# A change to a kernel

A Trainium2 kernel in Tile. Each change is traced through the code before it is run; then its result is given, and at the end why.

## The inputs

From the reference program:

~~~python
D_MODEL = 1024
BATCH = 1
SEQ = 1024
DEPTH = 2
GRID_W = 64
CTX_LEN = 256
N_MIXERS = 2
N_RWKV = (DEPTH + 1) // 2
N_ATTN = DEPTH // 2
RWKV_HEAD = 64
RWKV_HEADS = D_MODEL // RWKV_HEAD
DECAY_LORA = 64
AAA_LORA = 64
GATE_LORA = 128
GN_EPS = 64e-5
ATTN_HEAD = 64
ATTN_HEADS = D_MODEL // ATTN_HEAD
KV_HEADS = 4
KV_GROUP = ATTN_HEADS // KV_HEADS
Q_BLOCK = 128
ROPE_THETA = 10000.0
D_FF = 4 * D_MODEL
NORM_EPS = 1e-6
kernel_name = "hybrid_rwkv7_gqa_dit_block"
_drawn_inputs = setup_inputs
def setup_inputs(seed: int = 0) -> dict:
    key = jax.random.key(seed)
    ks = iter(jax.random.split(key, 48))
    D = D_MODEL
    nrm = lambda shape, std: jax.random.normal(next(ks), shape, jnp.float32) * std
    uni = lambda shape, lo, hi: jax.random.uniform(next(ks), shape, jnp.float32, lo, hi)
    qkv_w = (ATTN_HEADS + 2 * KV_HEADS) * ATTN_HEAD
    return {
        "x": nrm((BATCH, SEQ, D), 1.0),
        "c": nrm((BATCH, D), 1.0),
        "ctx": nrm((BATCH, CTX_LEN, D), 1.0),
        "c_ctx": nrm((D,), 1.0),
        "w_mod": nrm((DEPTH, D, 6 * D), 0.5 * D ** -0.5),
        "b_mod": nrm((DEPTH, 6 * D), 0.01),
        "norm_mix": 1.0 + nrm((DEPTH, D), 0.05),
        "norm_mlp": 1.0 + nrm((DEPTH, D), 0.05),
        "mlp_w1": nrm((DEPTH, D, D_FF), D ** -0.5),
        "mlp_w2": nrm((DEPTH, D_FF, D), D_FF ** -0.5),
        "rwkv_mu": uni((N_RWKV, 6, D), 0.0, 1.0),
        "rwkv_wr": nrm((N_RWKV, D, D), D ** -0.5),
        "rwkv_wk": nrm((N_RWKV, D, D), D ** -0.5),
        "rwkv_wv": nrm((N_RWKV, D, D), D ** -0.5),
        "rwkv_wo": nrm((N_RWKV, D, D), D ** -0.5),
        "rwkv_w0": uni((N_RWKV, 2, D), -4.0, 1.0),
        "rwkv_w1": nrm((N_RWKV, 2, D, DECAY_LORA), D ** -0.5),
        "rwkv_w2": nrm((N_RWKV, 2, DECAY_LORA, D), 0.5 * DECAY_LORA ** -0.5),
        "rwkv_a0": nrm((N_RWKV, 2, D), 0.1),
        "rwkv_a1": nrm((N_RWKV, 2, D, AAA_LORA), D ** -0.5),
        "rwkv_a2": nrm((N_RWKV, 2, AAA_LORA, D), 0.5 * AAA_LORA ** -0.5),
        "rwkv_g1": nrm((N_RWKV, D, GATE_LORA), D ** -0.5),
        "rwkv_g2": nrm((N_RWKV, GATE_LORA, D), GATE_LORA ** -0.5),
        "rwkv_k_k": 0.85 + nrm((N_RWKV, D), 0.05),
        "rwkv_k_a": 1.0 + nrm((N_RWKV, D), 0.05),
        "rwkv_r_k": nrm((N_RWKV, RWKV_HEADS, RWKV_HEAD), 0.1),
        "rwkv_ln_w": 1.0 + nrm((N_RWKV, D), 0.05),
        "rwkv_ln_b": nrm((N_RWKV, D), 0.01),
        "attn_wqkv": nrm((N_ATTN, D, qkv_w), D ** -0.5),
        "attn_q_norm": 1.0 + nrm((N_ATTN, ATTN_HEAD), 0.05),
        "attn_k_norm": 1.0 + nrm((N_ATTN, ATTN_HEAD), 0.05),
        "attn_wo": nrm((N_ATTN, ATTN_HEADS * ATTN_HEAD, D), (ATTN_HEADS * ATTN_HEAD) ** -0.5),
        "final_norm": 1.0 + nrm((D,), 0.05),
    }
def setup_inputs(seed=0):
    import zlib
    import numpy as np
    out = dict(_drawn_inputs(seed))
    spreads = {}
    factors = {'ctx': 2.69,
     'norm_mix': 3.235,
     'rwkv_w1': 5.583,
     'rwkv_w2': 5.604,
     'rwkv_a0': 7.787,
     'rwkv_k_k': 200.0,
     'rwkv_k_a': 4.688,
     'rwkv_ln_w': 34.191,
     'rwkv_ln_b': 200.0,
     'attn_q_norm': 48.557,
     'attn_k_norm': 40.773,
     'norm_mlp': 8.0}
    for name, (base, spread) in spreads.items():
        noise = np.random.default_rng([zlib.crc32(name.encode()), seed]).standard_normal(out[name].shape)
        drawn = base * np.exp(spread * noise) if base else spread * noise
        out[name] = __import__('jax').numpy.asarray(drawn.astype(out[name].dtype))
    for name, factor in factors.items():
        out[name] = (out[name] * factor).astype(out[name].dtype)
    return out
~~~

## The kernel

This version passes the check below. Parts that the changes do not touch are left out, as marked.

~~~python
import collections
import itertools
from contextlib import ExitStack
import numpy as np
import concourse.bass as bass
import concourse.tile as tile
from concourse import mybir
F32 = mybir.dt.float32
F32R = mybir.dt.float32r
AF = mybir.ActivationFunctionType
ALU = mybir.AluOpType
AX = mybir.AxisListType
PSUM = bass.MemoryType.PSUM
DRAM = bass.MemoryType.DRAM
D = 1024
KT = 8
NL = 1024
NX = 256
NT = NL + NX
FF = 4096
H = 64
TB = [(0, 512), (512, 512), (1024, 256)]
PB = 256
NC = PB // 32
# ... lines 25 to 32 left out
def layout(i):
# ... lines 34 to 59 left out
    ln = np.asarray(i["rwkv_ln_w"])[0].reshape(4, 2, 2, H)
# ... lines 61 to 100 left out
class K:
    def __init__(self, tc, I, O, ctx, dbg):
        self.tc, self.nc, self.I, self.O, self.ctx, self.dbg = tc, tc.nc, I, O, ctx, dbg
        self.const = ctx.enter_context(tc.tile_pool(name="const", reuse_waits="tile", bufs=1))
        self.dram = ctx.enter_context(tc.tile_pool(name="dram", reuse_waits="tile", bufs=1, space=DRAM))
        self.c, self.S, self.tables = {}, {}, None
# ... lines 107 to 118 left out
    def order(self, late, early):
        self.tc.add_manual_dep(late.ins, early.ins.name, mybir.DependencyInfo(mybir.DependencyClass.NoSync, mybir.DependencyReason.DATA), reason="order")
# ... lines 121 to 151 left out
def mod_part(k, l, c, pool, psum, tag, halves=None):
    nc, W, M = k.nc, 512, 4
    ps = psum.tile([128, 512], F32, name="ps_mod", tag=tag)
    for half in range(2):
        if halves:
            ws = [halves.tile([128, NT], F32, name="wmod", tag=t)[:, :2 * W].rearrange("p (k w) -> p k w", k=2) for t in ("hid_h", "hid_l")]
        else:
            ws = [pool.tile([128, 4, W], F32, name="wmod", tag="wmod")]
# ... lines 160 to 162 left out
        for _ in range(4):
# ... lines 164 to 168 left out
    ps = psum.tile([128, 512], F32, name="ps_mod", tag=tag)
# ... lines 170 to 174 left out
def drain(*gens):
    for g in gens:
        for _ in g:
            pass
def weave(main, n, *tracks):
    state = [[0, *t, *(0, n)[len(t) - 2:]] for t in tracks]
    for i, _ in enumerate(main):
        for t in state:
            while i >= t[3] and t[0] < t[1] * (i + 1 - t[3]) / (t[4] - t[3]):
                t[0] += 1
                next(t[2], None)
    drain(*(t[2] for t in state))
def _chain(gens):
    for g in gens:
        yield from g
# ... lines 190 to 199 left out
    nc.scalar.activation(y, y, AF.Exp, scale=-0.5)
# ... lines 201 to 204 left out
def load_w(k, pools, src, n, eng="gpsimd"):
# ... lines 206 to 217 left out
        ps = psum.tile([128, 512], F32, name="ps_pj", tag=tag)
# ... lines 219 to 229 left out
def project_wide(k, ws, xs, psum, blocks, tag="pj"):
    nc = k.nc
    out = [[(t0, n, psum.tile([128, 512], F32, name="ps_pj", tag=tag)) for t0, n in blocks] for _ in ws]
    for kt in range(KT):
        xh, xl = xs[kt]
        sl = slice(kt * 128, kt * 128 + 128)
        for (hi, lo), parts in zip(ws, out):
# ... lines 237 to 240 left out
def mix(k, h, ct, j, out, t0=0, n=NT, pool=False):
# ... lines 242 to 245 left out
    else:
        nc.scalar.activation(out[:, :n], h[:, t0:t0 + n], AF.Copy, scale=om)
    e = min(t0 + n, NL)
    if t0 < NL:
        rows = lambda a, b: a[:, b:b + e - t0].rearrange("p (r c) -> p r c", c=64)
        kind = ct // 2
        if kind == 0:
            o, i = rows(out, 0)[:, :, 1:], rows(h, t0)[:, :, :63]
        elif kind == 1:
            o, i = rows(out, 0)[:, :, :63], rows(h, t0)[:, :, 1:]
# ... lines 256 to 258 left out
        else:
            b = min(e, NL - 64)
            o, i = out[:, 0:b - t0], h[:, t0 + 64:b + 64]
        nc.vector.scalar_tensor_tensor(o, i, mu, o, ALU.mult, ALU.add)
    if t0 + n > NL:
        if ct < 4:
            o, i = out[:, NL + 1 - t0:NT - t0], h[:, NL:NT - 1]
        else:
            o, i = out[:, NL - t0:NT - 1 - t0], h[:, NL + 1:NT]
        nc.vector.scalar_tensor_tensor(o, i, mu, o, ALU.mult, ALU.add)
class Norm:
# ... lines 270 to 283 left out
    def rstd(self, psum, tag):
        k, nc, e = self.k, self.k.nc, self.blocks[-1][0] + self.blocks[-1][1]
        m, y, t = (self.col[:, j, :e // 128] for j in range(3))
        ps = psum.tile([128, 512], F32, name="ps_n", tag=tag)
# ... lines 288 to 290 left out
        for t0, n in self.blocks:
# ... lines 292 to 295 left out
            nc.scalar.copy(self.acc[:, t0:t0 + n], ps[:, :n])
    def apply(self, ct, x, t0, n, gain, shift, out):
        nc, s = self.k.nc, 0 if t0 < NL else 1
        nc.vector.tensor_tensor(out, x[:, t0:t0 + n], self.acc[:, t0:t0 + n], ALU.mult)
        nc.gpsimd.tensor_scalar(out, out, gain[:, ct, s:s + 1], shift[:, ct, s:s + 1], ALU.mult, ALU.add)
    def apply_split(self, x, gain, shift, xs):
        nc = self.k.nc
        for ct, (hi, lo) in enumerate(xs):
            for b, (t0, n) in enumerate(self.blocks):
                s, sl = int(t0 >= NL), slice(t0, t0 + n)
# ... lines 306 to 309 left out
def rwkv_consts(k):
    k.ctile("PT", [128, KT, 2, 41], pool=k.rc)
    k.ctile("zr", [128, KT, NT // 128, 2], pool=k.rc)
    dt = lambda n, shape: k.dram.tile(shape, F32, name="d_" + n, tag="d_" + n)
    S = k.S
    S["lg1"] = dt("lg1", [128, NT])
    S["h"] = [dt(f"h{ct}", [128, NT]) for ct in range(KT)]
# ... lines 317 to 328 stand in the diff
    k.nc.vector.tensor_tensor(rkb, rk, k.c["bones"][:, 0:128:64].unsqueeze(1).to_broadcast([128, KT, 2]), ALU.mult)
def lora1(k, h, j, nm, xw, wp, pw):
    nc = k.nc
    wl = wp.tile([128, KT, 128], F32, name="wl", tag="wl", bufs=1)
    nc.sync.dma_start(out=wl, in_=k.I[nm])
    for t0, n in TB:
        ps = pw.tile([128, 512], F32, name="ps_lo", tag="pw")
# ... lines 336 to 347 left out
        for hid, own, oth in ((f, slice(0, 64), slice(64, 128)), (b, slice(64, 128), slice(0, 64))):
            nc.scalar.copy(hid[own], t[own, :n])
# ... lines 350 to 352 left out
def phase_a(k, hs, ps, ls, pg):
    tc, nc, S = k.tc, k.nc, k.S
    hp = hs.enter_context(tc.tile_pool(name="hp", reuse_waits="tile", bufs=1, side="right"))
    h = [hp.tile([128, NT], F32, name=f"h{ct}", tag=f"h{ct}") for ct in range(KT)]
    pt = ps.enter_context(tc.tile_pool(name="pt", reuse_waits="tile", bufs=1, space=PSUM))
    with ExitStack() as e2:
        xp = e2.enter_context(tc.tile_pool(name="xp", reuse_waits="tile", bufs=1))
        wp = e2.enter_context(tc.tile_pool(name="wmp", reuse_waits="tile", bufs=2))
        sp = e2.enter_context(tc.tile_pool(name="sqp", reuse_waits="tile", bufs=3))
        x = []
        for ct in range(KT):
            t = xp.tile([128, NT], F32, name=f"x{ct}", tag=f"x{ct}")
            nc.sync.dma_start(out=t, in_=k.I["xt"][ct])
            x.append(t)
        nm = Norm(k, xp, (sp, "n_sq"), TB)
        for ct in range(KT):
            nm.add(ct, x[ct])
        drain(*(mod_part(k, 0, c, wp, pt, "pt") for c in range(4)))
        g0 = mod_gain(k, 0, 1, "norm_mix0", "g_mix0")
        pn = e2.enter_context(tc.tile_pool(name="pn", reuse_waits="tile", bufs=3, space=PSUM))
# ... lines 373 to 379 left out
    pp = ps.enter_context(tc.tile_pool(name="pp", reuse_waits="tile", bufs=4, space=PSUM))
    xw = hs.enter_context(tc.tile_pool(name="xw", reuse_waits="tile", bufs=5, side="right"))
    xh = ls.enter_context(tc.tile_pool(name="xh", reuse_waits="tile", bufs=8))
    w1 = ls.enter_context(tc.tile_pool(name="w1", reuse_waits="tile", bufs=2))
    w2 = ls.enter_context(tc.tile_pool(name="w2", reuse_waits="tile", bufs=3))
    ev = ls.enter_context(tc.tile_pool(name="ev", reuse_waits="tile", bufs=2))
    def mixed(h, kt, j, xw, pool=False):
        a = xh.tile([128, NT], F32R, name="xhi", tag="xhi")
        l = xh.tile([128, NT], F32R, name="xlo", tag="xlo")
        for t0, n in TB:
            t = xw.tile([128, 512], F32, name="xj", tag="xj")
            mix(k, h, kt, j, t, t0, n, pool)
            nc.scalar.copy(a[:, t0:t0 + n], t[:, :n])
# ... lines 393 to 396 left out
    def outputs(nm, wn, xs, kp=None):
        for ct in range(KT):
            wts = [load_w(k, (w1, w2), k.I[wn][ct][:, a * 4:a * 4 + 4].rearrange("p k m -> p (k m)"), 512) for a in range(2)]
            e = []
            for part in project(k, wts, xs, pp, TB[2:] + TB[:2] if nm == "v" else TB, KT, fine=True):
                yield
                if part is None:
                    continue
                t0, n, ps = part
                t = kp.tile([128, 512], F32, name="pj_k", tag="pj_k", bufs=4) if kp else ev.tile([128, 512], F32, name="pj_sb", tag="pj_sb")
                nc.scalar.copy(t[:, :n], ps[:, :n])
                if nm == "v":
                    v_tokens(k, t, ct, t0, n, ev, pt)
                    if t0 == NL:
                        v_rows(k, ct, 32, 40)
                    elif t0 + n == NL:
# ... lines 413 to 416 left out
            if kp:
                kk_norm(k, e, ct, kp, pt)
    def late():
        xs = []
        with tc.tile_pool(name="xw2", reuse_waits="tile", bufs=2) as xw2:
# ... lines 422 to 428 left out
    wm = hs.enter_context(tc.tile_pool(name="wm", reuse_waits="tile", bufs=1, side="right"))
    mods = _chain([mod_part(k, l, c, wm, pg, "g") for l, c in [(0, c) for c in range(4, 12)] + [(1, c) for c in range(4)]])
    lora = lambda j, nm: lora1(k, h, j, nm, xw, xw, k.pw)
    with tc.tile_pool(name="kkp", reuse_waits="tile", bufs=1) as kp:
# ... lines 433 to 439 left out
        ps = pt.tile([128, 512], F32, name="ps_kk", tag="pt")
        nc.tensor.matmul(ps[:, :n], k.c["bones"], sq[:, t0:t0 + n], start=True, stop=True)
        nc.scalar.activation(sq[:, t0:t0 + n], ps[:, :n], AF.Ln, bias=k.c["eps"][:, 1:2])
    nc.scalar.activation(sq, sq, AF.Exp, scale=-0.5)
# ... lines 444 to 452 left out
    ps = pt.tile([128, 4, 128], F32, name="ps_vt", tag="pt")
# ... lines 454 to 463 left out
def first_chunk(d, blk):
    return 0 if blk == 4 else NC + (3 - blk if d else blk) * NC
class Prep:
    def __init__(self, k, wk, ip, pw, pg):
        nc = k.nc
        self.k, self.wk, self.ip, self.pw, self.pg, self.inv = k, wk, ip, pw, pg, iter(())
        for n in ("smask", "gmask"):
            k.cload(n, pool=wk)
    def weights(self, ct):
        k, nc, wk = self.k, self.k.nc, self.wk
        raw = wk.tile([128, 2, 2, 128], F32, name="l2raw", tag="KB", bufs=2)
        nc.sync.dma_start(out=raw, in_=k.I["lo2"][:, :, :, ct * 128:ct * 128 + 128])
        hi = wk.tile([128, 2, 2, 128], F32R, name="l2hi", tag="l2hi")
        lo = wk.tile([128, 2, 2, 128], F32R, name="l2lo", tag="l2lo")
        nc.scalar.copy(hi, raw)
        nc.gpsimd.tensor_tensor(lo, raw, hi.bitcast(F32), ALU.subtract)
        return hi, lo
    def fetch(self, U, ct, blk, u0, d, B):
        B["in"] = self.wk.tile([128, 3, PB], F32, name="ld", tag="ld", bufs=3)
        self.k.nc.sync.dma_start(out=B["in"], in_=self.k.S["in"][ct][:, :, blk * PB:blk * PB + PB])
    def half(self, U, ct, blk, u0, d, B):
        k, nc, S, wk = self.k, self.k.nc, self.k.S, self.wk
        t0, n0 = blk * PB, first_chunk(d, blk)
        at = slice(None) if d == 0 else slice(NC - 1, None, -1)
        ch = lambda a: a.rearrange("p (c t) -> p c t", t=CL)
        pr, ct2 = divmod(ct, 2)
        if d == 0:
            if U["ct"] != ct:
                U["wts"], U["ct"] = self.weights(ct), ct
            B["wts"], B["kd"] = U["wts"], []
        yield
        wts, (rt, kt, kn) = B["wts"], (B["in"][:, j] for j in range(3))
        ps = self.pw.tile([128, 2, PB], F32, name="ps_l2", tag="pw")
        for i in range(2):
            for j in range(2):
                mm = nc.tensor.matmul(ps[:, i, :], wts[j][:, i, d, :], k.c[f"hid_{('lw1', 'la1')[i]}{d}"][:, t0:t0 + PB],
# ... lines 500 to 502 left out
        s = wk.tile([128, NC, 33], F32, name="sgw", tag="sgw", bufs=2)
        nc.gpsimd.memset(s[:, :, 0:1], 0.0)
        nc.scalar.activation(s[:, :, 1:33], ps[:, 0].rearrange("p (c t) -> p c t", t=CL), AF.Tanh, bias=k.c["hw0"][:, d, ct:ct + 1], scale=0.5)
        a = wk.tile([128, PB], F32, name="av", tag="av", bufs=2)
        nc.scalar.activation(a, ps[:, 1], AF.Tanh, bias=k.c["ha0"][:, d, ct:ct + 1], scale=0.5)
        yield
        nc.scalar.activation(s[:, :, 1:33], s[:, :, 1:33], AF.Identity, bias=k.c["eps"][:, 3:4], scale=0.5)
        kd = wk.tile([128, PB], F32, name="kd", tag="kd", bufs=4)
        B["kd"].append(kd)
        nc.scalar.activation(kd, a, AF.Identity, bias=k.c["omhka"][:, 0, ct:ct + 1], scale=k.c["hka"][:, 0, ct:ct + 1])
# ... lines 513 to 518 left out
        PX = wk.tile([128, NC, 33], F32, name="PX", tag="PX", bufs=2)
        nc.scalar.activation(PX, s, AF.Exp, scale=DECAY_C)
        PM = s
        nc.scalar.activation(PM, s, AF.Exp, scale=-DECAY_C)
        yield
        nc.scalar.copy(k.c["PT"][:, ct, d, n0 + 1 - d:n0 + 1 - d + NC], PM[:, at, 32])
        KB = wk.tile([128, NC, 2, CL], F32, name="KB", tag="KB", bufs=2)
        AR = wk.tile([128, NC, 64], F32, name="AR", tag="AR", bufs=2)
# ... lines 527 to 530 left out
        nc.vector.scalar_tensor_tensor(KB[:, at, 1 - ct2], ch(a), -0.5, pi, ALU.mult, ALU.mult)
        yield
        nc.vector.tensor_tensor(AR[:, at, 32:64], ch(rt), pq, ALU.mult)
        nc.vector.tensor_tensor(KB[:, at, ct2], ch(kd), pi, ALU.mult)
        yield
        G = wk.tile([128, NC, 64], F32, name="G", tag=f"G{d}")
        KT_ = wk.tile([128, NC // 2, 2, 32, 2], F32, name="KT", tag=f"KT{d}")
        for c in range(2):
            nc.vector.transpose(KT_[:, :, :, :, c], KB[:, c::2])
        mask = k.c["gmask"].rearrange("p (a b e) -> p a b e", a=2, b=2)[:, ct2, d].unsqueeze(1).to_broadcast([128, NC, 64])
        if "Lr" not in U:
            U["Lr"] = [wk.tile([128, 32, 32], F32, name=f"Lr{e}", tag=f"Lr{e}") for e in range(2)]
        gk = self.pg.tile([128, NC, 64], F32, name="ps_g", tag="g")
        for c in range(NC):
            for h in range(2):
                rows, anti = slice(h * 64, h * 64 + 64), slice(64 - h * 64, 128 - h * 64)
                mm = nc.tensor.matmul(gk[anti, c, :], KB[rows, c].rearrange("p b t -> p (b t)"), AR[rows, c, :], start=True, stop=True,
                                 tile_position=(h * 64, 64 - h * 64))
            if c == NC // 2 - 1:
# ... lines 550 to 554 left out
        for h in range(2):
            q = QUAD[ct2, h] * 32
            nc.scalar.copy(U["Lr"][d][q:q + 32, u0:u0 + NC, :], gk[q:q + 32, :, 0:32])
        yield
        yield
        for t, anti in ((AR, 0), (G, 1)):
            for half in range(2):
                nc.sync.dma_start(out=own_rows(S["ST"], pr, ct2 * 2 + d, n0, half, anti), in_=t[half * 64:half * 64 + 64].rearrange("p (i c) e -> p i (c e)", c=2))
# ... lines 563 to 569 stand in the diff
            nc.gpsimd.tensor_tensor(zs, B["kd"][0], B["kd"][1], ALU.add)
            nc.gpsimd.tensor_tensor(zs, rt, zs, ALU.mult)
            ps = self.pw.tile([128, 2, 2], F32, name="ps_z", tag="pw")
            for b in range(2):
                nc.tensor.matmul(ps[:, b, :], zs[:, b * 128:b * 128 + 128], k.c["rkb"][:, ct], start=True, stop=True)
            nc.scalar.copy(k.c["zr"][:, ct, blk * 2:blk * 2 + 2, :], ps)
        yield
    def invert(self, Lr, dst, engs):
        k, nc, ip = self.k, self.k.nc, self.ip
        M = ip.tile([128, 2, 32, 32], F32, name="Tm", tag="Tm")
        N = [ip.tile([128, 32, 32], F32, name="Tn", tag=f"Tn{d}") for d in range(2)]
# ... lines 581 to 586 left out
        for i in range(31):
            for d in range(2):
                e = getattr(nc, engs[d])
                s = i if d == 0 else 31 - i
                rows, cols = (slice(s + 1, 32), slice(0, s + 1)) if d == 0 else (slice(0, s), slice(s, 32))
                r, w = rows.stop - rows.start, cols.stop - cols.start
                t = ip.tile([128, 256], F32, name="To", tag=f"To{d}")
                o = t[:, :r * w].rearrange("p (a b) -> p a b", b=w)
                e.tensor_tensor(o, M[:, d, rows, s:s + 1].to_broadcast([128, r, w]), N[d][:, s:s + 1, cols].to_broadcast([128, r, w]), ALU.mult)
                e.tensor_tensor(N[d][:, rows, cols], N[d][:, rows, cols], o, ALU.add)
                yield
        out = ip.tile([128, 32, 2, 32], F32, name="TTo", tag="Tm")
# ... lines 599 to 601 left out
        for pr, u0, nch, n0 in dst:
            nc.sync.dma_start(out=granules(k.S["ST"], pr, 8, n0, nch), in_=out[:, u0:u0 + nch].rearrange("p (i c) d j -> p i (c d j)", c=2))
        yield
    def units(self, kinds, eng):
        work = []
        for p in kinds:
            U = {"ct": None}
            if p is None:
                todo = [(ct, 4, (ct // 2 * NC,) * 2) for ct in range(KT)]
                U["dst"] = [(e, e * NC, NC, 0) for e in range(4)]
            else:
                todo = [(p * 2 + e, blk, tuple(first_chunk(d, blk) - NC for d in range(2))) for e in range(2) for blk in range(4)]
                U["dst"] = [(p, 0, 32, NC)]
            for i, (ct, blk, u0) in enumerate(todo):
# ... lines 616 to 622 stand in the diff
            if tick % PREP_II == 0 and work:
                U, args, last = work.pop(0)
                active.append((self.half(*args), U, last))
                if args[4] == 0 and len(work) > 1:
                    self.fetch(*work[1][1])
            tick += 1
            pend += active[-1][1]["pace"]
            while pend >= 1:
                next(self.inv, None)
                pend -= 1
            for a in list(active):
                g, U, last = a
                with self.k.tc.high_priority(offset=1500):
                    more = next(g, 1) is None
                if more:
                    yield
                else:
                    active.remove(a)
                    if last:
                        drain(self.inv)
                        self.inv, pend = self.invert(U["Lr"], U["dst"], (next(eng), next(eng))), 0.0
                        for _ in range(4):
                            next(self.inv)
PREP_II = 5
PREP_PIECES = 80 * 13
INV_PIECES = 68
LEAD = -14
LAG = 6
class Lanes:
    def __init__(self, k, es):
        tc, nc = k.tc, k.nc
        sb = lambda n, b: es.enter_context(tc.tile_pool(name=n, reuse_waits="tile", bufs=b))
        ps = lambda n, b: es.enter_context(tc.tile_pool(name=n, reuse_waits="tile", bufs=b, space=PSUM))
# ... lines 656 to 686 stand in the diff
    def __init__(self, k, L, pr, y):
        self.k, self.L, self.pr, self.y = k, L, pr, y
        self.seen = set()
# ... lines 690 to 696 stand in the diff
        i, c = divmod(s, 2)
# ... lines 698 to 706 stand in the diff
        T = self.T
        xu = L.px.tile([128, 2, 2, 64], F32, name="ps_x", tag="xu")
# ... lines 709 to 715 stand in the diff
            q = QUAD[ct2, h] * 32
            nc.tensor.matmul(xu[q:q + 32, 1, d, :], T[:, d, q // 32, :], X[:, d, :], start=True, stop=True, tile_position=(0, q))
        lo, hi = sorted((2 * gf + c, 2 * gb + 1 - c))
        first = lo not in self.seen
        self.seen |= {lo, hi}
# ... lines 721 to 727 stand in the diff
            i2, c2 = divmod(s + 1, 2)
            pst = L.pss.tile([128, 2, 2, 64], F32, name="ps_s", tag="s")
            for ct2, h, d in units:
                nc.tensor.matmul(pst[h * 64:h * 64 + 64, ct2, d, :], ls[:, h, ln, d, ct2, :, c], sv(h, ct2, d), start=True, stop=True, tile_position=(0, h * 64))
# ... lines 732 to 738 stand in the diff
            q = QUAD[ct2, h] * 32
            L.last = nc.tensor.matmul(psy[q:q + 32, d ^ rev, :], stack(ct2, h, d, 32), sv(h, ct2, d), start=True, stop=True, tile_position=(0, q))
        o = self.y[:, lo:hi + 1:hi - lo, :]
        if first:
            nc.scalar.copy(o, psy)
        else:
            nc.vector.tensor_tensor(o, o, psy, ALU.add)
    def run(self):
        for s in range(self.n):
            if self.pr % 2 and s % 2 == 0 and s // 2 + 1 < len(self.seq):
                self.L.load(self.k, self.pr // 2, s // 2 + 1)
            yield from self.step(s)
            yield
def side_by_side(*gens):
    gens = list(gens)
    while gens:
        for g in list(gens):
            try:
                next(g)
# ... lines 758 to 768 stand in the diff
    def __init__(self, k, pr, y, pool):
        nc = k.nc
        self.k, self.pr, self.y, self.pool = k, pr, y, pool
        self.t = pool.tile([128, 8], F32, name=f"ro_t{pr}", tag=f"ro_t{pr}")
        self.st = pool.tile([128, 3, 40], F32, name=f"ro_st{pr}", tag=f"ro_st{pr}", bufs=1)
    def gates(self):
        for a in range(2):
            for h in range(2):
                q = QUAD[a, h] * 32
                for c in range(4):
                    self.k.nc.vector.tensor_copy(self.st[q:q + 32, 2, c::4], self.k.c["zr"][c * 32:c * 32 + 32, self.pr * 2 + a, :, h])
# ... lines 780 to 783 left out
    def center(self, b, late):
        nc, st = self.k.nc, self.st
        sl, yb = self.block(b)
        nc.vector.tensor_reduce(st[:, 0, sl], yb, AX.X, ALU.add)
        nc.vector.tensor_scalar(st[:, 0, sl], st[:, 0, sl], -1.0 / H, 0.0, ALU.mult, ALU.add)
        yield
        (nc.vector if late else nc.gpsimd).tensor_tensor(yb, yb, self.wide(st[:, 0, sl]), ALU.add)
        yield
        sq = self.pool.tile([128, 8, 64], F32, name="ro_sq", tag="ro_sq")
        if late:
            nc.scalar.activation(sq, yb, AF.Square)
        else:
            nc.gpsimd.tensor_tensor(sq, yb, yb, ALU.mult)
        yield
        nc.vector.tensor_reduce(st[:, 1, sl], sq, AX.X, ALU.add)
        yield
    def scale(self, b, late):
        k, nc, st = self.k, self.k.nc, self.st
        sl, yb = self.block(b)
        rsqrt(k, st[:, 0, sl], st[:, 1, sl], 1.0 / H, k.c["eps"][:, 2:3], st[:, 1, sl], self.t)
        yield
        nc.vector.tensor_tensor(yb, yb, self.wide(st[:, 0, sl]), ALU.mult)
        yield
        (nc.vector if late else nc.gpsimd).tensor_tensor(yb, yb, k.c["lnq"][:, self.pr].unsqueeze(1).to_broadcast([128, 8, 64]), ALU.mult)
        yield
    def bonus(self, b, pool):
        nc = self.k.nc
        sl, yb = self.block(b)
        v = pool.tile([128, 8, 64], F32, name="ro_v", tag="ro_v", bufs=1) if self.pr % 2 else self.pool.tile([128, 8, 64], F32, name="ro_v", tag="ro_sq")
        for a, h in itertools.product(range(2), range(2)):
            q = QUAD[a, h] * 32
            self.sent = nc.sync.dma_start(out=v[q:q + 32], in_=self.k.S["V"][a, h, :, b * 4:b * 4 + 4, :, self.pr].rearrange("s g c e -> s (g c) e"))
        nc.gpsimd.tensor_tensor(v, v, self.wide(self.st[:, 2, sl]), ALU.mult)
        nc.vector.tensor_tensor(yb, yb, v, ALU.add)
    def out(self, b, wk, pw, tag, xs):
        k, nc, pr, y, t0 = self.k, self.k.nc, self.pr, self.y, b * PB
        self.bonus(b, wk)
        yield
        pg = pw.tile([128, 2, PB], F32, name="ps_gt", tag=tag)
        for a in range(2):
            ct = pr * 2 + a
            nc.tensor.matmul(pg[:, a], k.c["lg2"][:, ct * 128:ct * 128 + 128], k.c["hid_lg1"][:, t0:t0 + PB], start=True, stop=True)
        g = wk.tile([128, 2, PB], F32, name="ro_g", tag="ro_g")
        nc.scalar.copy(g, pg)
        ps = pw.tile([128, 8, 64], F32, name="ps_yt", tag=tag)
# ... lines 829 to 833 left out
        for a in range(2):
            ga = g[:, a]
            nc.vector.scalar_tensor_tensor(ch(ga), ps[:, :, 32 - a * 32:64 - a * 32], k.vec("ln_b", pr * 2 + a), ch(ga), ALU.add, ALU.mult)
            hi, lo = (x[:, t0:t0 + PB] for x in xs[pr * 2 + a])
            nc.scalar.copy(hi, ga)
# ... lines 839 to 841 left out
    return [(pool.tile([128, n], F32R, name=f"xh{ct}", tag=f"xh{ct}"), pool.tile([128, n], F32R, name=f"xl{ct}", tag=f"xl{ct}")) for ct in cts]
def phase_ab(k, xstack):
    tc, nc, S = k.tc, k.nc, k.S
    with ExitStack() as es:
        k.rc = es.enter_context(tc.tile_pool(name="rc", reuse_waits="tile", bufs=1))
# ... lines 847 to 854 stand in the diff
                k.ctile(f"hid_{n}{d}", [128, NT], F32R, pool=rsp)
        rproj, vproj = phase_a(k, hs, ps, ls, pg)
# ... lines 857 to 867 stand in the diff
        y = [yp.tile([128, 40, 64], F32, name=f"y{p}", tag=f"y{p}") for p in range(4)]
        ro = [Readout(k, p, y[p], rn) for p in range(4)]
        def early():
            k.cload("lnq", pool=rn)
            k.tables = nc.scalar.preload_act_table_set("natural_log_exp_and_others")
            k.order(k.tables, L.copied)
            yield from _chain([r.gates() for r in ro])
            for r in ro:
                yield from r.center(4, False)
# ... lines 877 to 889 stand in the diff
        x = [xp.tile([128, NT], F32, name=f"xr{ct}", tag=f"xr{ct}") for ct in range(KT)]
        pr = es.enter_context(tc.tile_pool(name="prd", reuse_waits="tile", bufs=2, space=PSUM))
        pp = es.enter_context(tc.tile_pool(name="pp", reuse_waits="tile", bufs=5, space=PSUM))
        rcn = es.enter_context(tc.tile_pool(name="rcn", reuse_waits="tile", bufs=1, side="right"))
        k.cload("lg2", pool=rcn)
        nc.sync.dma_start(out=k.ctile("hid_lg1", [128, NT], pool=rcn), in_=S["lg1"])
        rg = es.enter_context(tc.tile_pool(name="rg", reuse_waits="tile", bufs=2, side="right"))
# ... lines 897 to 903 stand in the diff
        def part(blocks):
            for ct in range(KT):
                wts = [load_w(k, (w1, w2), k.I["wo"][ct][:, a * 4:a * 4 + 4].rearrange("p k m -> p (k m)"), 512) for a in range(2)]
                for t0, n, ps in project(k, wts, xs, pp, blocks, KT):
                    gated(k, 0, 2, ct, t0, n, ps, x[ct])
# ... lines 909 to 918 stand in the diff
            for ct in range(KT):
                for t0, n in TB:
                    t = tmp.tile([128, 512], F32, name="o_db", tag="ro_z")
                    nc.vector.tensor_tensor(t[:, :n], xs[ct][0][:, t0:t0 + n].bitcast(F32), xs[ct][1][:, t0:t0 + n].bitcast(F32), ALU.add)
                    nc.sync.dma_start(out=k.O["o"][ct][:, t0:t0 + n], in_=t[:, :n])
        for ct in range(KT):
            k.dump("x1", ct, x[ct])
    return xs, x, nm, xp
def gated(k, l, which, ct, t0, n, ps, x):
    g = k.c[f"mod{l}"][:, which * 8 + ct, 0 if t0 < NL else 1:][:, 0:1]
# ... lines 929 to 931 left out
def mlp(k, l, ws, xs, x, blocks, pools, norm):
    nc = k.nc
    w1, w2, hp, tmp, pp = pools
    for c in range(8):
        hid = []
        early = []
        for f in range(4):
            if c == 0 and f == 0:
                early = project_wide(k, ws, xs, pp, blocks)
            elif not early:
# ... lines 942 to 944 left out
            for t0, n, ps in early.pop(0) if early else project(k, [wts], xs, pp, blocks, KT):
# ... lines 946 to 949 left out
                nc.scalar.copy(hi[:, t0:t0 + n], q[:, :n])
# ... lines 951 to 965 left out
        for t0, n, ps in project(k, [wts], xs, pp, blocks, KT):
            gated(k, l, 2, ct, t0, n, ps, x[ct])
        norm.add(ct, x[ct])
def dense_pools(k, es):
# ... lines 970 to 973 left out
    pp = es.enter_context(tc.tile_pool(name="pp", reuse_waits="tile", bufs=8, space=PSUM))
    return w1, w2, tmp, hp, pp
def phase_c(k, xs, x, nm, xp):
    tc, nc, S = k.tc, k.nc, k.S
    S["x2"] = [k.dram.tile([128, NL], F32, name=f"d_x2{ct}", tag=f"d_x2{ct}") for ct in range(KT)]
    with ExitStack() as es:
        w1, w2, tmp, hp, pp = dense_pools(k, es)
        nm.tmp = tmp, "m_q"
        ws = first_weights(k, 0)
        nm.rstd(pp, "pj")
        drain(*(mod_part(k, 1, c, tmp, pp, "pj", hp) for c in range(4, 8)))
        nm.apply_split(x, mod_gain(k, 0, 4, "norm_mlp0", "g_mlp0"), k.c["mod0"][:, 24:32, :], xs)
        nm = Norm(k, xp, (tmp, "m_q"), TB)
        mlp(k, 0, ws, xs, x, TB, (w1, w2, hp, tmp, pp), nm)
        for ct in range(KT):
            nc.sync.dma_start(out=S["x2"][ct], in_=x[ct][:, :NL])
            k.dump("x2", ct, x[ct])
        ws = [load_w(k, k.wp, k.I["wqkv"][8 + c].rearrange("p k m -> p (k m)"), KT * 128) for c in range(2)]
        nm.rstd(pp, "pj")
        drain(*(mod_part(k, 1, c, tmp, pp, "pj", hp) for c in range(8, 12)))
        nm.apply_split(x, mod_gain(k, 1, 1, "norm_mix1", "g_mix1"), k.c["mod1"][:, 0:8, :], xs)
    k.xstack.close()
    return ws
def load_q(k, pools, ct):
    nc, S, qs = k.nc, k.S, []
    for e in range(2):
        o = slice(e * 64, e * 64 + 64)
        Q, Q2 = (pools[ct % len(pools)].tile([128, NL], F32R, name=f"{n}{e}", tag=f"{n}{e}") for n in ("Q", "M"))
# ... lines 1002 to 1006 left out
def maxima(k, cts, qs, mp, pmx, psm, line):
    nc, rows = k.nc, iter(())
    def row(ct, e, mc):
        m = mp.tile([128, 8], F32, name="mq", tag="mq")
        line(nc.vector.tensor_reduce(m, mc, AX.X, ALU.max), "v")
        yield
        ps = psm[0].tile([128, 512], F32, name="ps_mt", tag=psm[1])
        line(nc.tensor.matmul(ps[:8, :128], m, k.c["ident"], start=True, stop=True))
        r = mp.tile([8, 128], F32R, name="mr", tag="mr")
        nc.scalar.activation(r, ps[:8, :128], AF.Copy, scale=-1.0)
        nc.sync.dma_start(out=k.S["mr"][ct][e].rearrange("(t q) -> t q", q=128), in_=r.bitcast(F32))
        nc.sync.dma_start(out=qs[ct][e][1][64:65].bitcast(F32), in_=k.S["mr"][ct][e:e + 1])
    for ct, e in itertools.product(cts, range(2)):
# ... lines 1020 to 1033 left out
        rows = row(ct, e, mc)
    drain(rows)
def phase_d(k, ws, xs, kp, qp, mp):
    tc, nc, S = k.tc, k.nc, k.S
    LB = TB[:2]
    for n in ("qh", "ql"):
        S[n] = [k.dram.tile([128, NL], F32, name=f"d_{n}{ct}", tag=f"d_{n}{ct}") for ct in range(KT)]
# ... lines 1041 to 1043 left out
    k.V = kp.tile([128, 10, 256], F32, name="Vat", tag="Vat")
    qk = k.cload("qkn")
    nc.vector.tensor_scalar(qk[:, 0:1], qk[:, 0:1], 0.125, 0.0, ALU.mult, ALU.add)
    with ExitStack() as es:
# ... lines 1048 to 1050 left out
        wk = es.enter_context(tc.tile_pool(name="wk3", reuse_waits="tile", bufs=2))
        pp = es.enter_context(tc.tile_pool(name="pp", reuse_waits="tile", bufs=6, space=PSUM))
        pt = es.enter_context(tc.tile_pool(name="pt", reuse_waits="tile", bufs=2, space=PSUM))
# ... lines 1054 to 1087 left out
        for t in range(10):
            ps = pp.tile([128, 512], F32, name="ps_pv", tag="pj")
            for kt in range(KT):
                hi, lo = wv[kt // 4]
                ws = slice(kt % 4 * 256, kt % 4 * 256 + 256)
# ... lines 1093 to 1095 left out
        for ct in range(KT):
# ... lines 1097 to 1110 left out
            if ct > 1:
                drain(itertools.islice(mx, MXD))
    return qs
def phase_e(k, outs, qs, qp, mp):
    tc, nc, S = k.tc, k.nc, k.S
    with ExitStack() as es:
        ep = es.enter_context(tc.tile_pool(name="ep", reuse_waits="tile", bufs=2))
        qp = (qp, *(es.enter_context(tc.tile_pool(name=f"qp{i}", reuse_waits="tile", bufs=1, side=side)) for i, side in ((1, "right"), (2, "left"))))
        pst = es.enter_context(tc.tile_pool(name="pst", reuse_waits="tile", bufs=2, space=PSUM))
        pmx = es.enter_context(tc.tile_pool(name="pmx", reuse_waits="tile", bufs=2, space=PSUM))
        psm = es.enter_context(tc.tile_pool(name="psm", reuse_waits="tile", bufs=1, space=PSUM))
        pav = es.enter_context(tc.tile_pool(name="pav", reuse_waits="tile", bufs=1, space=PSUM))
# ... lines 1123 to 1127 left out
        def values(u, p, kt, st):
            ct, half = u
            if kt == 0:
                st["av"] = pav.tile([128, 512], F32, name="ps_av", tag="av")
# ... lines 1132 to 1134 left out
            if kt == 9:
                st["o"] = ep.tile([128, 512], F32, name="ao", tag="ao")
# ... lines 1137 to 1157 left out
        units = [(ct, half) for ct in range(KT) for half in range(2)]
        late, done, post, at, sent = collections.deque(), None, iter(()), 0, 0
        mx = maxima(k, range(1, KT), qs, mp, (pmx, "mx"), (psm, "sm"), line)
        for i, (ct, half) in enumerate(units):
            a, sl, st = ct // 2, slice(half * 512, half * 512 + 512), {}
# ... lines 1163 to 1165 left out
            for kt in range(10):
# ... lines 1167 to 1174 left out
                if kt == 0:
                    first = p
                elif kt == 1:
                    st["acc"] = ep.tile([128, 2, 512], F32, name="acc", tag="acc")
# ... lines 1179 to 1195 left out
        drain(divided(*done))
# ... lines 1197 to 1202 left out
def phase_f(k, xs):
    tc, nc, S = k.tc, k.nc, k.S
    LB = TB[:2]
    with ExitStack() as es:
        xp = es.enter_context(tc.tile_pool(name="xres", reuse_waits="tile", bufs=1))
# ... lines 1208 to 1213 left out
        ws = first_weights(k, 1)
# ... lines 1215 to 1223 left out
def build(tc, I, O, dbg=None):
    with ExitStack() as ctx:
        k = K(tc, I, O, ctx, dbg)
        setup(k)
        with ExitStack() as xstack:
            xs, x, nm, xp = phase_ab(k, xstack)
            k.wp = [ctx.enter_context(tc.tile_pool(name=n, reuse_waits="tile", bufs=b)) for n, b in (("w1", 1), ("w2", 2))]
            ws = phase_c(k, xs, x, nm, xp)
            with ExitStack() as es:
                kp = es.enter_context(tc.tile_pool(name="kp", reuse_waits="tile", bufs=1))
# ... lines 1234 to 1237 left out
                xs = parts(xstack.enter_context(tc.tile_pool(name="xs1", reuse_waits="tile", bufs=1, side="right")), range(KT), NL)
                phase_e(k, xs, qs, qp, mp)
            phase_f(k, xs)
def kernel(**inputs):
# ... lines 1242 to 1245 left out
    for name, a in layout(inputs).items():
        arrays[f"in_{name}"] = a
        I[name] = nc.dram_tensor(f"in_{name}", a.shape, mybir.dt.from_np(a.dtype), kind="ExternalInput").ap()
# ... lines 1249 to 1253 left out
~~~

## The check

Each version is built for the chip and then run in the instruction-level simulator with its race detector on. The run must end, and the outputs must be finite and agree with the reference within bounds. A version can fail by a data race, a semaphore race, a deadlock, NaN or inf, wrong values, a read of memory that it has not written, or a refusal by the build. The simulator fills memory that was never written with NaN and refuses most reads of bytes that still belong to an earlier tile. Tile gives a tile its slot at its first write; tiles of one tag take their slots in the order in which the code first writes them, while other ready work may be reordered; a deadlock over slots is found when the kernel is built.

## Change 1, to the kernel above

~~~diff
--- before.py
+++ after.py
@@ -317,12 +317,12 @@
     S["in"] = [dt(f"in{ct}", [128, 3, NT]) for ct in range(KT)]
     S["vn"] = [dt(f"vn{ct}", [NT, 128]) for ct in range(KT)]
     S["V"] = dt("V", [2, 2, 32, 20, 2, 4, 64])
-    S["LS"] = dt("LS", [2, 20, 2, 32, 4, 2, 2, 2, 64])
-    S["ST"] = dt("ST", [128, 2, 20, 2, 9, 2, 64])
+    S["LS"] = [dt(f"LS{g}", [2, 20, 2, 32, 2, 2, 2, 2, 64]) for g in range(2)]
+    S["ST"] = [dt(f"ST{g}", [128, 20, 2, 9, 2, 64]) for g in range(2)]
 def own_rows(st, pr, u, n, half, anti):
     return granules(st, pr, (half ^ anti) * 4 + u, n, NC, slice(half * 64, half * 64 + 64))
 def granules(st, pr, u, n, num, rows=slice(None)):
-    return st[rows, pr // 2, n // 2:(n + num) // 2, pr % 2, u].rearrange("p i c e -> p i (c e)")
+    return st[pr // 2][rows, n // 2:(n + num) // 2, pr % 2, u].rearrange("p i c e -> p i (c e)")
 def head_sums(k):
     rkb = k.ctile("rkb", [128, KT, 2], pool=k.rc)
     rk = k.c["vec"][:, VEC["r_k"][0], :].unsqueeze(2).to_broadcast([128, KT, 2])
@@ -563,7 +563,7 @@
         for h in range(2):
             for f in range(2):
                 p = slice(h * 64 + f * 32, h * 64 + f * 32 + 32)
-                nc.sync.dma_start(out=S["LS"][h, n0 // 2:n0 // 2 + NC // 2, :, :, pr, d, ct2, f].rearrange("i b s e -> s (i b) e"),
+                nc.sync.dma_start(out=S["LS"][pr // 2][h, n0 // 2:n0 // 2 + NC // 2, :, :, pr % 2, d, ct2, f].rearrange("i b s e -> s (i b) e"),
                                   in_=KT_[p].rearrange("p g b e c -> p (g b) (e c)"))
         if d == 1:
             zs = B["kd"][0]
@@ -616,7 +616,7 @@
                 B = {}
                 for d in range(2):
                     work.append((U, (U, ct, blk, u0[d], d, B), i == len(todo) - 1 and d == 1))
-            U["pace"] = 2 * 34 / (2 * len(todo) * PREP_II - 8)
+            U["pace"] = 4 * 34 / (2 * len(todo) * PREP_II - 8)
         active, tick, pend = [], 0, 0.0
         self.fetch(*work[0][1])
         while work or active:
@@ -656,31 +656,34 @@
         vp = sb("vp", 1)
         self.gp, self.xp = sb("gp", 2), sb("xp2", 2)
         self.bp = sb("bp", 1)
-        self.px, self.pss, self.py = ps("px", 3), ps("pss", 2), ps("py", 2)
-        self.SV = [vp.tile([128, 2, 2, 4, 4, 64], F32, name=f"SV{b}", tag=f"SV{b}") for b in range(2)]
-        self.LS = [[vp.tile([128, 2, 2, 2, 2, 64, 2], F32, name=f"LS{lp}{b}", tag=f"LS{lp}{b}") for b in range(2)] for lp in range(2)]
+        self.px, self.pss, self.py = ps("px", 2), ps("pss", 2), ps("py", 1)
+        self.SV = [vp.tile([128, 2, 2, 4, 2, 64], F32, name=f"SV{b}", tag=f"SV{b}") for b in range(2)]
+        self.LS = [vp.tile([128, 2, 2, 2, 2, 64, 2], F32, name=f"LS{b}", tag=f"LS{b}") for b in range(2)]
         for b, a, h in itertools.product(range(2), range(2), range(2)):
             q = QUAD[a, h] * 32
-            (nc.gpsimd if b else nc.vector).memset(self.SV[b][q:q + 32, h, a], 0.0)
-        for h in range(2):
-            nc.vector.memset(self.SV[0][h * 64:h * 64 + 64, h, :, 0:4:3], 0.0)
-        for t in (self.LS[lp][b] for b in range(2) for lp in range(2)):
+            nc.vector.memset(self.SV[b][q:q + 32, h, a], 0.0)
+        for t in self.LS:
             for h in range(2):
                 rows = slice(h * 64, h * 64 + 64)
                 eye = k.c["ident"][rows, rows].unsqueeze(1).unsqueeze(3).to_broadcast([64, 8, 64, 2])
                 nc.scalar.copy(t[rows, h].rearrange("p l d a e c -> p (l d a) e c"), eye)
         self.ST = {}
-    def load(self, k, lp, i):
+    def start(self, k, g):
+        for h in range(2):
+            k.nc.vector.memset(self.SV[0][h * 64:h * 64 + 64, h, :, 0:4:3], 0.0)
+        self.load(k, g, 0)
+    def load(self, k, g, i):
         nc, S = k.nc, k.S
-        ST, LS, SV = self.gp.tile([128, 2, 9, 2, 64], F32, name="ST", tag=f"ST{lp}"), self.LS[lp][i % 2], self.SV[i % 2]
-        self.ST[lp, i] = ST
-        nc.sync.dma_start(out=ST.rearrange("p l u c e -> p (l u c e)"), in_=S["ST"][:, lp, i].rearrange("p l u c e -> p (l u c e)"))
+        ST, LS, SV = self.gp.tile([128, 2, 9, 2, 64], F32, name="ST", tag="ST"), self.LS[i % 2], self.SV[i % 2]
+        self.ST[g, i] = ST
+        nc.sync.dma_start(out=ST.rearrange("p l u c e -> p (l u c e)"), in_=S["ST"][g][:, i].rearrange("p l u c e -> p (l u c e)"))
         for h in range(2):
             anti = slice(64 - h * 64, 128 - h * 64)
-            nc.sync.dma_start(out=LS[anti, h].rearrange("p l d a e c -> p (l d a e c)"), in_=S["LS"][h, i, :, :, lp * 2:lp * 2 + 2].rearrange("b s l d a f e -> (b s) (l d a f e)"))
-        for a, h, d in itertools.product(range(2), range(2), range(2) if lp == 1 else ()):
+            nc.sync.dma_start(out=LS[anti, h].rearrange("p l d a e c -> p (l d a e c)"), in_=S["LS"][g][h, i].rearrange("b s l d a f e -> (b s) (l d a f e)"))
+        for a, h, d in itertools.product(range(2), range(2), range(2)):
             q = (QUAD[a, h] ^ 1) * 32
-            nc.sync.dma_start(out=SV[q:q + 32, h, a, 2 * d:2 * d + 2].rearrange("p c l e -> p (c l e)"), in_=S["V"][a, h, :, Chain.seq[i][d]].rearrange("s c l e -> s (c l e)"))
+            nc.sync.dma_start(out=SV[q:q + 32, h, a, 2 * d:2 * d + 2].rearrange("p c l e -> p c (l e)"),
+                              in_=S["V"][a, h, :, Chain.seq[i][d], :, g * 2:g * 2 + 2].rearrange("s c l e -> s c (l e)"))
 class Chain:
     seq = [(16 + i, 19 - i) for i in range(4)] + [(i, 15 - i) for i in range(16)]
     n = 40
@@ -690,7 +693,7 @@
     def inverses(self, s):
         k, (i, c) = self.k, divmod(s, 2)
         t = self.L.ST[self.pr // 2, i][:, self.pr % 2, 8, c, :].rearrange("p (d j) -> p d j", d=2).unsqueeze(2)
-        self.T = self.L.bp.tile([128, 2, 4, 32], F32, name="T", tag=f"T{self.pr}")
+        self.T = self.L.bp.tile([128, 2, 4, 32], F32, name="T", tag=f"T{self.pr % 2}")
         k.nc.gpsimd.tensor_tensor(self.T, t.to_broadcast([128, 2, 4, 32]), k.c["qmask"].unsqueeze(1).to_broadcast([128, 2, 4, 32]), ALU.mult)
     def step(self, s):
         k, nc, pr, L = self.k, self.k.nc, self.pr, self.L
@@ -698,9 +701,9 @@
         both = lambda c: slice(c, 4 - c, 3 - 2 * c)
         gf, gb = self.seq[i]
         rev, lp, ln = gf > gb, pr // 2, pr % 2
-        ST, ls, SV = L.ST[lp, i], L.LS[lp][i % 2], L.SV[i % 2]
+        ST, ls, SV = L.ST[lp, i], L.LS[i % 2], L.SV[i % 2]
         stack = lambda ct2, h, d, o: ST[:, ln, h * 4 + ct2 * 2 + d, c, o:o + 32]
-        sv = lambda h, ct2, d: SV[:, h, ct2, 2 * d + (c ^ d), pr, :]
+        sv = lambda h, ct2, d: SV[:, h, ct2, 2 * d + (c ^ d), ln, :]
         units = [(ct2, h, d) for d in range(2) for ct2 in range(2) for h in range(2)]
         if s == 0:
             self.inverses(0)
@@ -709,7 +712,7 @@
         for ct2, h, d in units:
             q = QUAD[ct2, h] * 32
             nc.tensor.matmul(xu[q:q + 32, 0, d, :], stack(ct2, h, d, 0), sv(h, ct2, d), start=True, stop=True, tile_position=(0, q))
-        X = L.xp.tile([128, 2, 64], F32, name="X", tag=f"X{pr}")
+        X = L.xp.tile([128, 2, 64], F32, name="X", tag=f"X{ln}")
         L.copied = nc.scalar.copy(X, xu[:, 0])
         yield
         for ct2, h, d in units:
@@ -721,7 +724,7 @@
         for ct2 in range(2):
             for h in range(2):
                 q = QUAD[ct2, h] * 32
-                (nc.vector.tensor_copy if first and ct2 == h == 0 else nc.scalar.copy)(SV[q:q + 32, h, ct2, both(c), pr, :], xu[q:q + 32, 1])
+                (nc.vector.tensor_copy if first and ct2 == h == 0 else nc.scalar.copy)(SV[q:q + 32, h, ct2, both(c), ln, :], xu[q:q + 32, 1])
         yield
         if s + 1 < self.n:
             self.inverses(s + 1)
@@ -732,7 +735,7 @@
             for h in range(2):
                 rows = slice(h * 64, h * 64 + 64)
                 pt = k.c["PT"][rows, pr * 2:pr * 2 + 2, :, s + 1].unsqueeze(3).to_broadcast([64, 2, 2, 64])
-                nc.vector.tensor_tensor(L.SV[i2 % 2][rows, h, :, both(c2), pr, :], pst[rows], pt, ALU.mult)
+                nc.vector.tensor_tensor(L.SV[i2 % 2][rows, h, :, both(c2), ln, :], pst[rows], pt, ALU.mult)
         yield
         psy = L.py.tile([128, 2, 64], F32, name="ps_y", tag="y")
         for ct2, h, d in units:
@@ -758,11 +761,11 @@
                 yield
             except StopIteration:
                 gens.remove(g)
-STAGES = (0, 5, 10, 11)
+STAGES = (0, 2, 4, 5)
 def staggered(gens):
-    for t in range(16 * Chain.n + 16):
+    for t in range(8 * Chain.n + 4):
         for l, g in enumerate(gens):
-            if t >= 4 * l and (t - 4 * l) % 16 in STAGES:
+            if t >= 4 * l and (t - 4 * l) % 8 in STAGES:
                 next(g, None)
         yield
 class Readout:
@@ -847,8 +850,8 @@
         rwkv_consts(k)
         head_sums(k)
         pw = k.pw = es.enter_context(tc.tile_pool(name="pw", reuse_waits="tile", bufs=1, space=PSUM))
-        ips, rs, ws, ls, hs, ps = (ExitStack() for _ in range(6))
-        pg = ps.enter_context(tc.tile_pool(name="pg", reuse_waits="tile", bufs=2, space=PSUM))
+        gs, ips, rs, ws, ls, hs, ps = (ExitStack() for _ in range(7))
+        pg = gs.enter_context(tc.tile_pool(name="pg", reuse_waits="tile", bufs=2, space=PSUM))
         rsp = rs.enter_context(tc.tile_pool(name="rs", reuse_waits="tile", bufs=1, side="right"))
         for n in ("lw1", "la1"):
             for d in range(2):
@@ -857,11 +860,11 @@
         hs.close()
         ip = ips.enter_context(tc.tile_pool(name="ip", reuse_waits="tile", bufs=1, side="right"))
         wk = ws.enter_context(tc.tile_pool(name="wk", reuse_waits="tile", bufs=1, side="right"))
-        prep, eng = Prep(k, wk, ip, pw, pg), iter(['gpsimd', 'gpsimd', 'gpsimd', 'vector', 'gpsimd', 'vector', 'gpsimd', 'vector', 'gpsimd', 'vector'])
+        prep, eng = Prep(k, wk, ip, pw, pg), iter(['gpsimd', 'gpsimd'] + ['gpsimd', 'vector'] * 4)
+        units = prep.units((0, None, 1, 2, 3), eng)
         drain(itertools.islice(rproj, 13))
-        weave(_chain([rproj, vproj]), 6 * KT - 13 + 4 + 6 * KT - LEAD, (PREP_PIECES, prep.units((0, 1, 2, None, 3), eng)))
-        drain(prep.inv)
-        for st in (ps, ls, ws):
+        weave(_chain([rproj, vproj]), 6 * KT - 13 + 4 + 6 * KT, (PREP_PIECES * 7 // 10, itertools.islice(units, PREP_PIECES * 7 // 10)))
+        for st in (ps, ls):
             st.close()
         rn = es.enter_context(tc.tile_pool(name="rn", reuse_waits="tile", bufs=1))
         yp = es.enter_context(tc.tile_pool(name="yp", reuse_waits="tile", bufs=1))
@@ -877,13 +880,19 @@
                 yield from r.scale(4, False)
         with ExitStack() as cs:
             L = Lanes(k, cs)
+            n = 8 * Chain.n + 4
             with tc.issue_after(k.late.ins):
-                for lp in range(2):
-                    L.load(k, lp, 0)
-            middle = _chain([_chain([r.center(b, False), r.scale(b, False)]) for b in (1, 2) for r in ro])
-            weave(staggered([Chain(k, L, p, y[p]).run() for p in range(4)]), 16 * Chain.n + 16, (4 * 4 + 4 * 7, early(), 16 * 5, 16 * 31), (8 * 7, middle, 16 * 33))
-        ips.close()
-        rs.close()
+                L.start(k, 0)
+            weave(staggered([Chain(k, L, p, y[p]).run() for p in (0, 1)]), n, (PREP_PIECES * 3 // 10, units))
+            drain(prep.inv)
+            for st in (ws, ips, rs):
+                st.close()
+            L.start(k, 1)
+            whole = _chain([_chain([r.center(b, False), r.scale(b, False)]) for b in (1, 2, 0, 3) for r in ro[:2]])
+            middle = _chain([_chain([r.center(b, False), r.scale(b, False)]) for b in (1, 2) for r in ro[2:]])
+            weave(staggered([Chain(k, L, p, y[p]).run() for p in (2, 3)]), n, (4 * 4 + 4 * 7, early(), 8 * 5, 8 * 20), (8 * 7, whole, 8 * 20, 8 * 33),
+                  (4 * 7, middle, 8 * 33))
+        gs.close()
         xs = parts(xstack.enter_context(tc.tile_pool(name="xs", reuse_waits="tile", bufs=1, side="right")), range(KT))
         k.xstack = xs_top = xstack.enter_context(ExitStack())
         xp = xs_top.enter_context(tc.tile_pool(name="xres", reuse_waits="tile", bufs=1, side="right"))
@@ -897,7 +906,7 @@
         w1, w2 = (es.enter_context(tc.tile_pool(name=n, reuse_waits="tile", bufs=2)) for n in ("w1", "w2"))
         outs = lambda b: _chain([r.out(b, rg, pr, "ro", xs) for r in ro])
         def ends():
-            for r in ro:
+            for r in ro[2:]:
                 yield from side_by_side(*(r.center(b, True) for b in (0, 3)))
                 yield from side_by_side(*(r.scale(b, True) for b in (0, 3)))
         nm = Norm(k, xp, (rn, "ro_sq"), TB)
@@ -909,10 +918,10 @@
                     yield
                 nm.add(ct, x[ct], blocks)
         end = ends()
-        weave(_chain([outs(b) for b in (4, 1, 2)]), 24, (4 * 14 // 2, end))
+        weave(_chain([outs(b) for b in (4, 1, 2)]), 24, (2 * 14 // 2, end))
         for ct in range(KT):
             k.order(nc.sync.dma_start(out=x[ct], in_=k.I["xt"][ct]), ro[ct % 4].sent)
-        weave(part([(NL, NX), (PB, 2 * PB)]), 16, (4 * 14 // 2, end, 0, 8), (16, _chain([outs(0), outs(3)]), 8))
+        weave(part([(NL, NX), (PB, 2 * PB)]), 16, (2 * 14 // 2, end, 0, 8), (16, _chain([outs(0), outs(3)]), 8))
         drain(part([(0, PB), (3 * PB, PB)]))
         tmp = rg
         if k.dbg and "o" in k.O:
~~~

### Trace

1. The diff, hunk by hunk.
- DRAM `LS` and `ST` become lists of two tiles, one per pair of lanes. `granules` indexes `st[pr // 2]`.
- `half`: its LS store goes to `S["LS"][pr // 2]` at `pr % 2`.
- `units`: pace doubled.
- `Lanes`: PSUM 3+2+2 becomes 2+2+1. SV and LS tiles halve and the ST tag is single. `start(k, g)` holds the state memset and load 0.
- `Chain`: tags `T{pr % 2}` and `X{ln}`; index `ln` replaces `pr` in SV.
- `staggered`: period 8, stages 0, 2, 4, 5, for 8·40+4 = 324 ticks.
- `phase_ab`: `pg` moves to stack `gs`; units order (0, None, 1, 2, 3); 70% of prep is woven with the projections and 30% with chains 0 and 1. Pools wk, ip and rs then close, and chains 2 and 3 run with `early`, `whole` and `middle`.
- Ends: only `ro[2:]`, counts halved.

2. Shapes. Old ST was `[128, 2, 20, 2, 9, 2, 64]`, indexed `[rows, pr//2, n//2.., pr%2, u]`; the new tile drops the second axis and keeps the rest. `load` reads `S["ST"][g][:, i]`, giving 2·9·2·64 = 2304 elements, the size of the SBUF tile. `S["LS"][g][h, i]` is b, s, l, d, a, f, e = 64 rows × 1024, and `LS[anti, h]` is 2·2·2·64·2 = 1024. V is `[a,h,s,g,c,pr,e]`; `V[a,h,:,granule,:,g*2:g*2+2]` gives 32×2×128, and `SV[q:q+32,h,a,2d:2d+2]` gives 32×2×128. All match. Both visible users of `granules` pass the list.

3. PSUM banks. During the projections: pw 1, pg 2, pt 1, pp 4 = 8. `ps` closes pt and pp, then Lanes add 2+2+1 = 5 to pw 1 and pg 2, making 8. An xu tile is 2·2·64·4 = 1 KiB, one bank. After `cs` exits, `gs.close()` frees pg; then pw 1, prd 2, pp 5 = 8. Closing follows stack order.

4. SBUF. Does the first chain weave fit beside wk, ip and rs, which used to be partly gone? In bytes, the new left side holds:
- SV 16384, LS 16384, ST 2·9216 = 18432, X 2048, T 2048: 55296.
- y: 4·10240 = 40960.
- rn: ro_sq 2048, lnq about 1024, st and t about 2048.

That is 101376 in all. The passing projection weave held wk, ip and rs on the right with xh (16·5120 = 81920), w1 (2·2048 at least), w2 (if three hi/lo pairs, 12288) and ev (4096 at least) on the left, about 102400 before the v tiles. The new peak does not exceed one that already fitted. The load_w lines are left out, so the w2 figure is inferred.

5. Does prep read `S["in"]` before rproj has written it, now that None is second? Main has 35 rproj items (13 taken first, 48 in all), then 52. Prep runs 728 pieces over 87 items, 8.37 each. Half j starts after about 13j−11 pieces. None's ct 7 is half 30, fetched when half 28 pops: 353 pieces, item 42. By then 13+43 = 56 main items have run, past the 48 of rproj. For ct 5: half 24, 301 pieces, item 35; 49 items run, past the 6·6 = 36 of ct 0 to 5. For ct 0: 171 pieces, item 20. The reads follow the writes, with a margin of about seven or eight items at the tightest.

6. What do chains 0 and 1 need from prep at `L.start(k, 0)`? Load 0 is granule 0, a context granule, written by unit None. None's last half (31) ends near tick 168. Its inversion is driven at 136/72 = 1.89 pieces a tick, so 68 pieces are done by about tick 204. Islice stops at 728 pieces, about tick 284. Unit 1 ends at tick 248, its inversion near tick 282, so its store may spill past the cut. Is it then late? It writes granules 4 to 19. Granule 4 is first loaded by lane 1 at s = 6, tick 52, when about 51 further prep pieces have run. It is traced in time.

7. End of prep. `weave` drains `units` wholly at its end, then `drain(prep.inv)` finishes unit 3's inversion, then `L.start(k, 1)`. Every ST1, LS1 and PT write precedes the group-1 loads. The engine list has 2+8 = 10 entries for five units × two.

8. Double buffers with lane 1 doing the loading. Load i+1 is traced at tick 16i+4. The last users of bank (i+1)%2 are granule i−1: lane 0 at tick 8(2i−1)+5 = 16i−3, lane 1 at 16i+1. Lane 0 first touches granule i+1 at `inverses(2i+2)`, tick 16i+12. i = 0: load 1 at 4, use at 12. i = 9: load at 148, use at 156. i = 18: load 19 at 292, use at 300. The ST tag has two slots for granules i and i+1, so no live third tile exists.

9. Stage counts. `step` yields three times and `run` once, four per step against four STAGES. Lane 1's last next is at 4+312+5 = 321 < 324, so all 40 steps are traced.

10. Group switch. Granule 19 uses bank 1; `start` clears columns 0:4:3, which are 2d+(0^d) = 0 and 3, the first chunk's state columns. Are stale x rows in the q quadrants a problem? They are finite, and the passing code already met stale x from granule i−2 there, because its zero memset ran once. Identity rows of LS are outside `anti` and survive. The state of s = 1 is written at s = 0. T: read at stage 2, reallocated at stage 3, so one slot suffices.

11. Readouts. Early: ticks 40 to 160, 44 pieces (16 gates, 16 center, 12 scale). First center is at tick 83; context of pair 3 finishes at 4+56+5 = 65. `whole` (56 pieces) runs 160 to 264 on pairs 0 and 1, already complete, after lnq is loaded by early. `middle` starts at 264; blocks 1 and 2 of pair 3 finish with s = 31 at tick 257. The tracks do not overlap, so the single `ro_sq` is not contested. zr is complete before `gates`.

12. Tail. `ends` on two readouts has 2·14 = 28 pieces: 14 are paced over the first weave and the rest drained at its end, so they are done before item 8 of the next, where outs(0) and outs(3) begin. Blocks 0 and 3 of pairs 0 and 1 were scaled in `whole`.

13. Order edges. `k.tables` is tied to the current `L.copied`, traced earlier. The `issue_after(k.late.ins)` block now also holds vector memsets, which get no edge because k.late is an `nc.sync` DMA, and k.late is older than the loads, so no cycle arises. Prep at high priority beside chains shares only pools whose tiles are released by their own later readers. Gpsimd touches no PSUM.

14. Weighing. No fault was found. The riskiest new accesses are the None unit's early fetch of ct 7, closed by the 56-against-48 count, and the SBUF sum, closed against the earlier peak. Hidden lines leave some doubt. The forecast is a pass.

Verdict before the run: it passes the check (chance of passing: 84 in 100).

### Result

The version passed the check.

## Why change 1 passed

A near version produced NaN or inf:

~~~text
NonfiniteError: d_ST0_137 has 16384 nan elements, 5.555555555555555%
~~~

From that version to this one:

~~~diff
--- before.py
+++ after.py
@@ -617,5 +617,5 @@
                 for d in range(2):
                     work.append((U, (U, ct, blk, u0[d], d, B), i == len(todo) - 1 and d == 1))
-            U["pace"] = 2 * 34 / (2 * len(todo) * PREP_II - 8)
+            U["pace"] = 4 * 34 / (2 * len(todo) * PREP_II - 8)
         active, tick, pend = [], 0, 0.0
         self.fetch(*work[0][1])
@@ -864,5 +864,5 @@
         units = prep.units((0, None, 1, 2, 3), eng)
         drain(itertools.islice(rproj, 13))
-        weave(_chain([rproj, vproj]), 6 * KT - 13 + 4 + 6 * KT, (PREP_PIECES * 3 // 5, itertools.islice(units, PREP_PIECES * 3 // 5)))
+        weave(_chain([rproj, vproj]), 6 * KT - 13 + 4 + 6 * KT, (PREP_PIECES * 7 // 10, itertools.islice(units, PREP_PIECES * 7 // 10)))
         for st in (ps, ls):
             st.close()
@@ -884,5 +884,5 @@
             with tc.issue_after(k.late.ins):
                 L.start(k, 0)
-            weave(staggered([Chain(k, L, p, y[p]).run() for p in (0, 1)]), n, (PREP_PIECES * 2 // 5, units))
+            weave(staggered([Chain(k, L, p, y[p]).run() for p in (0, 1)]), n, (PREP_PIECES * 3 // 10, units))
             drain(prep.inv)
             for st in (ws, ips, rs):
~~~

The place that decides is the first load of granule 4 by chains 0 and 1. Unit 1's inversion must have traced its store into `S["ST"]`, slot u = 8, before that load; a load traced first has no write to depend on. That rule comes from tracing order in the code; the message shows the effect.

In the near version `PREP_PIECES * 3 // 5` stops at 624 pieces, about prep tick 244. Unit 1's last half ends at tick 248. At pace 68/72, the 64 inversion pieces left take 68 ticks, to about 316. The load comes at chain tick 52, after 67 more pieces, about prep tick 270, so the store is not yet traced.

The message fits. One granule of ST0 holds 128·2·9·2·64 = 294912 elements, and 16384 is 1/18 of it: u = 8 of one lane. Lane 1 at granule 4 is the likely pair; the message names neither.

With `4 * 34` the pieces take 34 ticks, to about 282. `* 7 // 10` puts the cut at 728 pieces, about tick 284, and the load near 304. The near diff changes both together; either alone was not run.

On a chip. No chip run of this version is shown, and a pass in the simulator leaves that open.

The trace in hindsight. The forecast was right. Step 6 decided it: unit 1's inversion ends near tick 282, and granule 4 is loaded at chain tick 52, after about 51 further pieces, near prep tick 304. Step 14 names the early fetch and the SBUF sum as riskiest and leaves out step 6's store, the one the near version broke. The 13 pieces a half, the 68 of an inversion and step 5's item counts rest on constants, since some yields are left out; step 4's w2 share was inferred. The pass settles the SBUF space, at the build, and the early fetch in the simulator only.

To carry over. When a producer generator is split across a consumer loop, convert its piece counts to ticks and check that each unit's last store, here the paced inversion's, is traced before the consumer's first load of those bytes.
